# A change to a kernel

A Trainium2 kernel in Tile. Each change is traced through the code before it is run; then its result is given, and at the end why.

## The inputs

From the reference program:

~~~python
D_MODEL = 2048
BATCH = 1
SEQ = 256
DEPTH = 2
N_EVEN = (DEPTH + 1) // 2
N_ODD = DEPTH // 2
A_HEAD_DIM = 64
A_HEADS = D_MODEL // 128
A_KV_HEADS = A_HEADS // 8
A_WIDTH = A_HEADS * A_HEAD_DIM
A_KV_WIDTH = A_KV_HEADS * A_HEAD_DIM
WINDOW = 128
A_BLOCK = 128
ROPE_THETA = 10000.0
B_HEAD_DIM = 128
B_HEADS = (D_MODEL // 2) // B_HEAD_DIM
B_WIDTH = B_HEADS * B_HEAD_DIM
B_CHUNK = 16
LB_FLOOR = 1e-30
C_HEAD_DIM = 128
C_HEADS = D_MODEL // C_HEAD_DIM
C_WIDTH = C_HEADS * C_HEAD_DIM
C_BLOCK = 128
EVEN_SPLITS = [A_WIDTH, A_KV_WIDTH, A_KV_WIDTH, A_WIDTH, B_WIDTH, B_WIDTH, B_WIDTH, B_WIDTH]
EVEN_IN = sum(EVEN_SPLITS)
EVEN_MIX = A_WIDTH + B_WIDTH
ODD_IN = 4 * C_WIDTH
EPS = 1e-6
HEAD_DIM = 128
N_HEADS = D_MODEL // HEAD_DIM
BRANCH_WIDTH = N_HEADS * HEAD_DIM
DSWA_PATTERNS = ((128, 1), (512, 4), (2048, 16))
N_GROUPS = 3
DSWA_QBLOCK = 128
MOBA_BLOCK = 256
MOBA_TOPK = 3
MOBA_QCHUNK = 16
N_MIXERS = 2
N_A = (DEPTH + 1) // 2
N_B = DEPTH // 2
NEG = -1e30
def setup_inputs(seed=0):
    out = dict(first_inputs(seed))
    for name, value in second_inputs(seed + 1).items():
        if name != "x":
            out[name + "_2"] = value
    return out
def setup_inputs(seed=0):
    import zlib
    import numpy as np
    out = dict(_drawn_inputs(seed))
    spreads = {}
    factors = {'ln_even': 4.323,
     'q_norm_a': 8.0,
     'k_norm_a': 8.0,
     'sinks_a': 8.0,
     'g_norm_b': 6.285,
     'ln_odd': 5.235,
     'norm_w_2': 8.0,
     'mod_b_2': 5.685,
     'final_norm_w_2': 2.843}
    for name, (base, spread) in spreads.items():
        noise = np.random.default_rng([zlib.crc32(name.encode()), seed]).standard_normal(out[name].shape)
        drawn = base * np.exp(spread * noise) if base else spread * noise
        out[name] = __import__('jax').numpy.asarray(drawn.astype(out[name].dtype))
    for name, factor in factors.items():
        out[name] = (out[name] * factor).astype(out[name].dtype)
    return out
~~~

## The kernel

This version passes the check below. Parts that the changes do not touch are left out, as marked.

~~~python
from collections import deque
from contextlib import ExitStack
import numpy as np
import concourse.bass as bass
import concourse.tile as tile
from concourse import mybir
from concourse._compat import with_exitstack
F32 = mybir.dt.float32
F32R = mybir.dt.float32r
I32 = mybir.dt.int32
AF = mybir.ActivationFunctionType
ALU = mybir.AluOpType
AX = mybir.AxisListType
D = 2048
NT = 256
NKC = 16
EPS = 1e-6
NEG = -1e30
RAW_B, HI_B, LO_B = 4, 5, 4
PAGE_B, T2_B = 10, 10
C_ID, C_ONE, C_NONE, C_NU, C_LT, C_LE, C_LET, C_GTT, C_COS, C_SIN = (
    0, 128, 256, 384, 512, 640, 768, 896, 1024, 1088)
C_W = 1152
L_W = 1536
def _consts():
    i = np.arange(128)
    cp = np.zeros((128, C_W), np.float32)
    cp[:, C_ID:C_ID + 128] = np.eye(128)
    cp[:, C_ONE:C_ONE + 128] = 1.0
    cp[:, C_NONE:C_NONE + 128] = -1.0
    cp[:, C_NU:C_NU + 128] = -(i[:, None] > i[None, :]).astype(np.float32)
    cp[:, C_LT:C_LT + 128] = i[:, None] < i[None, :]
    cp[:, C_LE:C_LE + 128] = i[None, :] <= i[:, None]
    cp[:, C_LET:C_LET + 128] = i[:, None] <= i[None, :]
    cp[:, C_GTT:C_GTT + 128] = i[:, None] > i[None, :]
    half = 32
    inv = (1.0 / (np.float32(10000.0) ** (np.arange(half, dtype=np.float32) / np.float32(half))))
    ang = np.arange(NT, dtype=np.float32)[:, None] * inv.astype(np.float32)[None, :]
    cos = np.cos(ang).astype(np.float32).reshape(2, 128, half).transpose(1, 0, 2)
    sin = np.sin(ang).astype(np.float32).reshape(2, 128, half).transpose(1, 0, 2)
    cp[:, C_COS:C_COS + 64] = cos.reshape(128, 64)
    cp[:, C_SIN:C_SIN + 64] = sin.reshape(128, 64)
    ce = np.zeros((128, L_W), np.float32)
    for l in range(7):
        m = 1 << l
        same = (i[:, None] // (2 * m)) == (i[None, :] // (2 * m))
        ok = same & ((i[:, None] // m) % 2 == 0) & ((i[None, :] // m) % 2 == 1)
        ce[:, l * 128:(l + 1) * 128] = ok
    cd = np.zeros((128, L_W), np.float32)
    t = np.arange(NT)
    dist = t[:, None] - t[None, :]
    for g, ok in enumerate([(dist >= 0) & (dist <= 128), (dist >= 0) & (dist % 4 == 0),
                            (dist >= 0) & (dist % 16 == 0), dist >= 0]):
        dm = np.where(ok, dist, 1e33).astype(np.float32)
        cd[:, g * 384:g * 384 + 128] = dm[:128, :128]
        cd[:, g * 384 + 128:g * 384 + 384] = dm[128:, :]
    return cp, ce, cd
class Act:
    def __init__(self):
        self.hi = [None] * 4
        self.lo = [None] * 4
class Chunk:
    def __init__(self, w, c0, n, mode="x", bm=False, done=None, done_b=None, kind="in"):
        self.w, self.c0, self.n, self.mode, self.bm = w, c0, n, mode, bm
        self.done, self.done_b, self.kind = done, done_b, kind
        self.ps = None
        self.pieces = []
        self.started = set()
class Raw:
    def __init__(self, kind, src, k, n):
        self.kind, self.src, self.k, self.n = kind, src, k, n
        self.t = None
        self.left = 0
class Piece:
    def __init__(self, raw, k0, nk, n, kc0):
        self.raw, self.k0, self.nk, self.n, self.kc0 = raw, k0, nk, n, kc0
        self.hi = self.lo = None
class ModUnit:
    def __init__(self, raw, part, col, kg, j):
        self.raw, self.part, self.col, self.kg, self.j = raw, part, col, kg, j
@with_exitstack
def two_stacks_kernel(ctx: ExitStack, tc: tile.TileContext, A, out, layers="EODM"):
    nc = tc.nc
    V, S, G, PE = nc.vector, nc.scalar, nc.gpsimd, nc.tensor
    P = lambda **k: ctx.enter_context(tc.tile_pool(**k))
    p_c = P(name="c", bufs=1)
    p_act = P(name="act", bufs=12)
    p_raw = P(name="raw", bufs=RAW_B)
    p_hi = P(name="whi", bufs=HI_B)
    p_lo = P(name="wlo", bufs=LO_B)
    p_pg = P(name="pg", bufs=PAGE_B)
    p_t2 = P(name="t2", bufs=T2_B)
    p_sm = P(name="sm", bufs=40)
    p_ps = P(name="ps", bufs=2, space=bass.MemoryType.PSUM)
    p_pb = P(name="pb", bufs=4, space=bass.MemoryType.PSUM)
    p_dr = P(name="dr", bufs=1, space=bass.MemoryType.DRAM)
    def page(n="pg"):
        return p_pg.tile([128, 1024], F32, tag="pg", name=n)
    def t2(n="t2", dt=F32):
        return p_t2.tile([128, 512], dt, tag="t2", name=n)
    def sm(n="sm"):
        return p_sm.tile([128, 16], F32, tag="sm", name=n)
    def bank(n="bk"):
        return p_pb.tile([128, 512], F32, tag="b", name=n)
    def act32r(n):
        return p_act.tile([128, 4, 256], F32R, tag="a", name=n)
    def mm(o, l, r, start=True, stop=True, **k):
        PE.matmul(o, l, r, start=start, stop=stop, skip_group_check=True, **k)
    def tr(o, i):
        PE.transpose(o, i, ident)
    def act(o, i, f, **k):
        S.activation(o, i, f, **k)
    def tt(o, a, b, op):
        V.tensor_tensor(o, a, b, op=op)
    def ts(o, a, s1, s2, op0, op1=None):
        if op1 is None:
            V.tensor_scalar(o, a, s1, None, op0=op0)
        else:
            V.tensor_scalar(o, a, s1, s2, op0=op0, op1=op1)
    def stt(o, a, s, b, op0, op1):
        V.scalar_tensor_tensor(o, a, s, b, op0=op0, op1=op1)
    MUL, ADD, SUB, MAX, MIN = ALU.mult, ALU.add, ALU.subtract, ALU.max, ALU.min
    x = p_c.tile([128, 2, D], F32, name="x")
    cp = p_c.tile([128, C_W], F32, name="cp")
    mh = p_c.tile([128, 16], F32, name="mh")
    cs = p_c.tile([128, 16], F32, name="cs")
    x1 = p_c.tile([1, 128], F32, name="x1")
    cr = p_c.tile([128, 2], F32R, name="cr")
    ident = cp[:, C_ID:C_ID + 128]
    ones = cp[:, C_ONE:C_ONE + 128]
    pri, bg = deque(), deque()
    width = [2]
    def adv(g):
        try:
            next(g)
            return True
        except StopIteration:
            return False
    def pump(npri=1):
        for _ in range(npri):
            if pri and not adv(pri[0]):
                pri.popleft()
        for g in list(bg)[:width[0]]:
            if not adv(g):
                bg.remove(g)
    def flush_pri():
        while pri:
            if not adv(pri[0]):
                pri.popleft()
    def flush_until(cond, what):
        n = 0
        while not cond():
            pump()
            n += 1
            assert n < 4000, what
    units = deque()
    raws = deque()
    live_raw = [0]
    n_hi, n_lo = [0], [0]
    hi_ptr = deque()
    def dma_ahead(most=RAW_B):
        while raws and live_raw[0] < most:
            r = raws.popleft()
            r.t = p_raw.tile([128, 2048], F32, tag="r", name="raw")
            nc.sync.dma_start(r.t.rearrange("p (k n) -> p k n", n=r.n), r.src)
            live_raw[0] += 1
    def raw_done(r):
        r.left -= 1
        if r.left == 0:
            live_raw[0] -= 1
    def split_hi():
        while hi_ptr and n_hi[0] < HI_B and hi_ptr[0].raw.t is not None:
            p = hi_ptr.popleft()
            p.hi = p_hi.tile([128, 1024], F32R, tag="h", name="whi")
            act(p.hi, p.raw.t[:, p.k0 * p.n:(p.k0 + p.nk) * p.n], AF.Copy)
            n_hi[0] += 1
    def split_lo(maxmod=2):
        nm = 0
        while units:
            u = units[0]
            if u.raw.t is None:
                return
            if isinstance(u, ModUnit):
                if nm >= maxmod:
                    return
                nm += 1
                mod_unit(u)
            else:
                if n_lo[0] >= LO_B or u.hi is None:
                    return
                u.lo = p_lo.tile([128, 1024], F32R, tag="l", name="wlo")
                V.tensor_sub(u.lo, u.raw.t[:, u.k0 * u.n:(u.k0 + u.nk) * u.n], u.hi.bitcast(F32))
                n_lo[0] += 1
            units.popleft()
            raw_done(u.raw)
            dma_ahead()
    def ahead():
        split_hi()
        split_lo()
        dma_ahead()
        split_hi()
    def release(p):
        p.hi = p.lo = None
        n_hi[0] -= 1
        n_lo[0] -= 1
    mod_acc = {}
    mod_row = {}
    def mod_unit(u):
        key = (u.part, u.col)
        src = u.raw.t[:, u.j * 512:(u.j + 1) * 512]
        kc = u.kg * 4 + u.j
        if kc == 0:
            mod_acc[key] = t2("macc")
            ts(mod_acc[key], src, cs[:, 0:1], None, MUL)
        else:
            stt(mod_acc[key], src, cs[:, kc:kc + 1], mod_acc[key], MUL, ADD)
        if kc == NKC - 1:
            bg.appendleft(mod_fin(key))
    def mod_fin(key):
        (i, p), col = key
        acc = mod_acc.pop(key)
        c0 = p * D + col * 512
        r = t2("mrow")
        G.dma_start(r[0:1, :], A["mod_b_2"][i, c0:c0 + 512].unsqueeze(0))
        nw = None
        if p == 1:
            nw = t2("mnw")
            G.dma_start(nw[0:1, :], A["norm_w_2"][i, col * 512:(col + 1) * 512].unsqueeze(0))
        hi, lo = t2("mhi", F32R), t2("mlo", F32R)
        yield
        act(hi, acc, AF.Copy)
        yield
        V.tensor_sub(lo, acc, hi.bitcast(F32))
        yield
        yield
        bk = bank("mb")
        mm(bk[0:1, :], cr[:, 0:1], hi, stop=False)
        mm(bk[0:1, :], cr[:, 0:1], lo, start=False)
        tt(r[0:1, :], r[0:1, :], bk[0:1, :], ADD)
        if p == 1:
            yield
            stt(r[0:1, :], r[0:1, :], 1.0, nw[0:1, :], ADD, MUL)
        if col == 0:
            mod_row[i, p] = p_dr.tile([D], F32, name=f"mod{i}{p}")
        G.dma_start(mod_row[i, p][col * 512:(col + 1) * 512].unsqueeze(0), r[0:1, :])
    def mod_units(parts):
        us = []
        for part in parts:
            i, p = part
            wv = A["mod_w_2"][i].rearrange("(p k) n -> p k n", k=16)
            for col in range(4):
                for kg in range(4):
                    c0 = p * D + col * 512
                    r = Raw("m", wv[:, kg * 4:kg * 4 + 4, c0:c0 + 512], 4, 512)
                    r.left = 4
                    for j in range(4):
                        us.append(ModUnit(r, part, col, kg, j))
        return us
    def silu_gen(ps, dst, after=None):
        a = dst
        act(a, ps, AF.Abs)
        yield
        act(a, a, AF.Exp, scale=-1.0)
        yield
        act(a, a, AF.Ln, bias=1.0)
        yield
        stt(a, ps, 0.0, a, MIN, SUB)
        yield
        act(a, a, AF.Exp)
        yield
        tt(a, a, ps, MUL)
        if after is not None:
            after()
    def silu2_gen(ps, dst):
        act(dst, ps, AF.Tanh, scale=0.5)
        yield
        stt(dst, dst, 1.0, ps, ADD, MUL)
    class Norm:
        def __init__(self, s_src, sh_src=None):
            self.s_src, self.sh_src = s_src, sh_src
            self.ss = None
            self.xs = [None] * 4
            self.sb = {}
            self.idx = [0, 0]
            self.h = {}
            self.r = {}
            self.sh = None
            self.ht = Act()
        def prefetch(self, c0, n):
            t = t2("sb")
            G.dma_start(t[:, 0:n], self.s_src()[c0:c0 + n].partition_broadcast(128))
            self.sb[c0] = t
        def load_shift(self):
            if self.sh_src is not None:
                self.sh = [page("sh"), page("sh")]
                for k in range(2):
                    G.dma_start(self.sh[k], self.sh_src()[k * 1024:(k + 1) * 1024].partition_broadcast(128))
        def chunk(self, c0, n, bs, last=True):
# ... lines 299 to 302 left out
            if self.xs[q] is None:
                self.xs[q] = p_act.tile([128, 2, 512], F32, tag="a", name="xs")
            o = c0 - q * 512
            for b in bs:
                j = t2("junk")
                act(j[:, 0:n], x[:, b, c0:c0 + n], AF.Square,
                    accum_out=self.ss[:, b * 8 + self.idx[b]:b * 8 + self.idx[b] + 1])
# ... lines 310 to 317 left out
        def rstd(self, b):
            r = sm("rstd")
            V.tensor_reduce(r[:, 0:1], self.ss[:, b * 8:b * 8 + 8], axis=AX.X, op=ADD)
            ts(r[:, 0:1], r[:, 0:1], 1.0 / D, EPS, MUL, ADD)
            G.tensor_tensor(r[:, 1:2], r[:, 0:1], mh[:, 0:1], op=ALU.pow)
            self.r[b] = r[:, 1:2]
        def hq(self, b):
            self.h[b] = [page("h"), page("h")]
            for q in range(4):
                o = self.h[b][q // 2][:, (q % 2) * 512:(q % 2) * 512 + 512]
                if self.sh is not None:
                    stt(o, self.xs[q][:, b, :], self.r[b],
                        self.sh[q // 2][:, (q % 2) * 512:(q % 2) * 512 + 512], MUL, ADD)
                else:
                    ts(o, self.xs[q][:, b, :], self.r[b], None, MUL)
# ... lines 333 to 346 left out
    def yT_gen(pg, q, gate=None):
        Y = yt[0]
# ... lines 349 to 351 left out
        yield
        yv = pg.rearrange("p (b f) -> p b f", b=2)
        Y.hi[q] = hi = act32r("yhi")
        lo = act32r("ylo")
        for k2 in range(2):
            bk = bank("yT")
            for k in range(2):
                for b in range(2):
                    kc = k2 * 2 + k
                    tr(bk[:, (k * 2 + b) * 128:(k * 2 + b + 1) * 128], yv[:, b, kc * 128:(kc + 1) * 128])
            bv = bk.rearrange("p (k t) -> p k t", k=2)
            act(hi[:, k2 * 2:k2 * 2 + 2, :], bv, AF.Copy)
# ... lines 364 to 366 left out
    def yS_gen(pg, q, gate=None):
        Y = yt[0]
        yield
        while gate is not None and not gate():
            yield
        Y.hi[q] = hi = act32r("yhi")
        lo = act32r("ylo")
        src = pg.rearrange("p (k t) -> p k t", k=4)
        act(hi, src, AF.Copy)
        yield
        V.tensor_sub(lo, src, hi.bitcast(F32))
        Y.lo[q] = lo
    def v3(ps):
        return ps.rearrange("p (b f) -> p b f", b=2)
    def ev_T(ps, scale, dst):
        t = page("qkT")
        act(t, ps, AF.Copy, scale=scale)
        dst.append(t.rearrange("p (h t) -> p h t", h=4))
        yield
    def ev_copy(ps, dst):
        t = page("v")
        act(t, ps, AF.Copy)
        dst.append(t.rearrange("p (b f) -> p b f", b=2))
        yield
    def then(gen, f):
        yield from gen
        f()
    def ev_silu(ps, dst, view):
        t = page("sg")
        yield from silu_gen(ps, t)
        dst.append(t.rearrange(view, h=4))
    def ev_silu2(ps, dst, view):
        t = page("sg")
        yield from silu2_gen(ps, t)
        dst.append(view(t))
    def layer_E():
        cl = p_c.tile([128, L_W], F32, tag="cl", name="cl")
        W = A["w_in_even"][0]
        tb = p_pg.tile([128, 1024], F32, tag="pg", name="ropetab")
        ms = p_t2.tile([128, 512], F32, tag="t2", name="emisc")
        gn = ms[:, 0:128]
        qw, kw = ms[:, 128:192], ms[:, 192:256]
        sinkb = ms[:, 256:272]
        lb = ms[:, 272:280]
        lbt = ms[:, 280:288]
        colA = ms[:, 288:296]
        colC = ms[:, 296:304]
        colCA = ms[:, 304:312]
        col1 = ms[:, 312:320]
        colk = ms[:, 320:328]
        cos = cp[:, C_COS:C_COS + 64].rearrange("p (b f) -> p b f", b=2)
        sin = cp[:, C_SIN:C_SIN + 64].rearrange("p (b f) -> p b f", b=2)
        tabs = []
        def load():
            nc.sync.dma_start(cl, A["const_e"])
            G.dma_start(qw, A["q_norm_a"][0].partition_broadcast(128))
            G.dma_start(kw, A["k_norm_a"][0].partition_broadcast(128))
            G.dma_start(sinkb, A["sinks_a"][0].partition_broadcast(128))
            G.dma_start(gn, A["g_norm_b"][0].partition_broadcast(128))
            G.dma_start(lbt, A["lower_bounds"][0].rearrange("(h p) -> p h", p=128))
        def prepare():
            for k, (w, sc) in enumerate([(qw, 0.125), (kw, 1.0)]):
                Ct = tb[:, k * 256:k * 256 + 128].rearrange("p (b f) -> p b f", b=2)
                St = tb[:, k * 256 + 128:k * 256 + 256].rearrange("p (b f) -> p b f", b=2)
                w1 = w[:, None, 0:32].to_broadcast([128, 2, 32])
                w2 = w[:, None, 32:64].to_broadcast([128, 2, 32])
                stt(Ct[:, :, 0:32], cos, sc, w1, MUL, MUL)
                stt(Ct[:, :, 32:64], cos, sc, w2, MUL, MUL)
                stt(St[:, :, 0:32], sin, -sc, w2, MUL, MUL)
                stt(St[:, :, 32:64], sin, sc, w1, MUL, MUL)
                tabs.append((Ct, St))
            tt(lb, lbt, lbt, SUB)
            act(lb, lb, AF.Exp)
            V.reciprocal(colA, lb)
            tt(lb, lb, colA, MUL)
            tt(lb, lb, lb, SUB)
            ts(col1, lb, -1.0, 1.0, MUL, ADD)
# ... lines 444 to 477 left out
        def ev_kv(ps):
            prepare()
            yield
            pv = v3(ps)
            st["v"] = va = t2("va").rearrange("p (b f) -> p b f", b=2)[:, :, 0:128]
            act(va, pv[:, :, 128:256], AF.Copy)
            kz = page("kz").rearrange("p (v z t) -> p v z t", v=2, z=2)
            G.memset(kz, 0.0)
            akr = t2("akr").rearrange("p (b v z d) -> p b v z d", b=2, v=2, z=2)
            yield from rope(pv[:, :, 0:128], 2, tabs[1], akr[:, :, :, 0, :])
            for b in range(2):
# ... lines 489 to 518 left out
        def ev_g(ps, c):
            t = page("ag")
            yield from silu_gen(ps, t)
            while st["ny", c] < 4:
                yield
            y = st.pop(("y", c)).rearrange("p b f -> p (b f)")
            tt(y, y, t, MUL)
            bg.appendleft(yT_gen(y, c, gate=late))
        def pair(c, p):
# ... lines 528 to 532 left out
            mm(Yb[:, 0:256], qT[:, p, 128:256], kz[:, c, :, 0:128])
            s = t2("s")
            G.memset(s[:, 0:256], NEG)
            act(s[:, 256:512], Yb[:, 0:256], AF.Copy)
# ... lines 537 to 553 left out
            yield
            tt(l[:, 0:4], l[:, 0:4], l[:, 8:12], ADD)
            V.reciprocal(l[:, 4:8], l[:, 0:4])
            yield
            bk = bank("pT")
            for k in range(4):
                tr(bk[:, k * 128:(k + 1) * 128], s4[:, k, :])
            pT = page("pT")
            act(pT[:, 0:256], bk[:, 0:256], AF.Copy)
            b2 = bk[:, 256:512].rearrange("p (z i) -> p z i", z=2)
            for o, cm in ((256, C_LET), (512, C_GTT)):
                tt(pT[:, o:o + 256].rearrange("p (z i) -> p z i", z=2), b2,
                   cp[:, None, cm:cm + 128].to_broadcast([128, 2, 128]), MUL)
            yield
            yield
            ob = bank("oA")
            v0, v1 = va[:, 0, c * 64:c * 64 + 64], va[:, 1, c * 64:c * 64 + 64]
            for z in range(2):
                mm(ob[:, z * 64:z * 64 + 64], pT[:, z * 128:(z + 1) * 128], v0)
                mm(ob[:, 128 + z * 64:192 + z * 64], pT[:, 256 + z * 128:384 + z * 128], v1, stop=False)
                mm(ob[:, 128 + z * 64:192 + z * 64], pT[:, 512 + z * 128:640 + z * 128], v0, start=False)
            yield
            for b in range(2):
                tt(y[:, b, p * 128:(p + 1) * 128].rearrange("p (z d) -> p z d", z=2),
                   ob[:, b * 128:(b + 1) * 128].rearrange("p (z d) -> p z d", z=2),
                   l[:, 4 + 2 * b:6 + 2 * b, None].to_broadcast([128, 2, 64]), MUL)
            st["ny", c] += 1
            if st["ny", c] == 4:
                st.pop(("q", c))
        def ev_f(ps, hf):
            a, b1, n = page("fa"), page("fb"), page("fn")
            act(a, ps, AF.Abs)
            yield
            act(a, a, AF.Exp, scale=-1.0)
            yield
            act(a, a, AF.Ln, bias=1.0)
            yield
            stt(b1, ps, 0.0, a, MIN, SUB)
            stt(n, ps, 0.0, a, MAX, ADD)
            yield
            act(n, n, AF.Exp, scale=-1.0)
            for h in range(4):
                c = hf * 4 + h
                act(a[:, h * 256:(h + 1) * 256], b1[:, h * 256:(h + 1) * 256], AF.Abs, bias=colCA[:, c:c + 1])
            yield
            act(a, a, AF.Exp, scale=-1.0)
            for h in range(4):
                c = hf * 4 + h
                w = slice(h * 256, (h + 1) * 256)
                ts(n[:, w], n[:, w], col1[:, c:c + 1], colk[:, c:c + 1], MUL, ADD)
                ts(b1[:, w], b1[:, w], colC[:, c:c + 1], colA[:, c:c + 1], ADD, MAX)
            yield
            act(a, a, AF.Ln, bias=1.0)
            yield
            tt(b1, b1, a, ADD)
            st["lf", hf], st["k", hf] = b1, n
        def ev_bq(ps, hf):
            t = page("bq")
            yield from silu_gen(ps, t)
            st["bq", hf] = t
            bg.append(levels(hf))
        def ev_bi(ps, hf):
            t = page("bi")
            act(t, ps, AF.Copy)
            st["bi", hf] = t.rearrange("p (b f) -> p b f", b=2)
            yield
        def ev_bg(ps, hf):
            t = page("bg")
            yield from silu_gen(ps, t)
            t4 = t.rearrange("p (g d) -> p g d", d=128)
            tt(t4, t4, gn[:, None, :].to_broadcast([128, 8, 128]), MUL)
            st["bg", hf] = t.rearrange("p (b f) -> p b f", b=2)
        def levels(hf):
            q, k, Pp = st.pop(("bq", hf)), st.pop(("k", hf)), st.pop(("lf", hf))
            Sp = page("S")
            G.memset(Sp, 0.0)
            Ad = [t2("A0"), t2("A1")]
            h4 = lambda a: a.rearrange("p (h t) -> p h t", h=4)
            yield
            yield
            for b in range(2):
                bk = bank("dg")
                for h in range(4):
                    w = slice(b * 128, (b + 1) * 128)
                    mm(bk[:, h * 128:(h + 1) * 128], h4(k)[:, h, w], h4(q)[:, h, w])
                tt(h4(Ad[b]), h4(bk), ident[:, None, :].to_broadcast([128, 4, 128]), MUL)
            yield
            vw = lambda a, m: a.rearrange("p (n z m) -> p n z m", z=2, m=m)
            def expo(l):
                m = 1 << l
                E = page("E")
                act(vw(E, m)[:, :, 1, :], vw(Pp, m)[:, :, 1, :], AF.Exp)
                act(vw(E, m)[:, :, 0, :], vw(Sp, m)[:, :, 0, :], AF.Exp)
                return E
            def factors(l, E):
                m = 1 << l
                vE, vP, vS = vw(E, m), vw(Pp, m), vw(Sp, m)
                if l < 7:
                    nb = 512 // m
                    tt(vS[:, :, 0, :], vS[:, :, 0, :], vP[:, :, 1, m - 1:m].to_broadcast([128, nb, m]), ADD)
                    tt(vP[:, :, 1, :], vP[:, :, 1, :], vP[:, :, 0, m - 1:m].to_broadcast([128, nb, m]), ADD)
                tt(vE[:, :, 1, :], vE[:, :, 1, :], vw(q, m)[:, :, 1, :], MUL)
                tt(vE[:, :, 0, :], vE[:, :, 0, :], vw(k, m)[:, :, 0, :], MUL)
            def products(l, E):
                if l < 7:
                    for b in range(2):
                        bk = bank("lv")
                        w = slice(b * 128, (b + 1) * 128)
                        for h in range(4):
                            mm(bk[:, h * 128:(h + 1) * 128], h4(E)[:, h, w], h4(E)[:, h, w])
                        V.copy_predicated(
                            h4(Ad[b]),
                            cl[:, None, l * 128:(l + 1) * 128].bitcast(I32).to_broadcast([128, 4, 128]), h4(bk))
                else:
                    bk = bank("lv")
                    for h in range(4):
                        mm(bk[:, h * 128:(h + 1) * 128], h4(E)[:, h, 0:128], h4(E)[:, h, 128:256])
                    act(Ax, bk, AF.Copy)
            Ax = t2("A01")
            E = expo(0)
            yield
            factors(0, E)
            yield
            for l in range(1, 8):
                En = expo(l)
                yield
                products(l - 1, E)
                factors(l, En)
                E = En
                yield
            del En
            yield
            products(7, E)
            del E, Sp, Pp, q, k
            while ("bi", hf) not in st:
                yield
            yield
            v = st.pop(("bi", hf))
            os_ = []
            for b in range(2):
                bk = bank("oB")
                for h in range(4):
                    w = slice(h * 128, (h + 1) * 128)
                    mm(bk[:, w], Ad[b][:, w], v[:, b, w], stop=(b == 0))
                    if b == 1:
                        mm(bk[:, w], Ax[:, w], v[:, 0, w], start=False)
                o = t2("oB")
                act(o, bk, AF.Copy)
                os_.append(o)
            yield
            r = sm("rB")
            for b in range(2):
                sq = t2("sqB")
                act(sq, os_[b], AF.Square)
                V.tensor_reduce(r[:, b * 4:b * 4 + 4], h4(sq), axis=AX.X, op=ADD)
            ts(r[:, 0:8], r[:, 0:8], 1.0 / 128, EPS, MUL, ADD)
            r2 = sm("rB2")
            G.tensor_tensor(r2[:, 0:8], r[:, 0:8], mh[:, 0:8], op=ALU.pow)
            while ("bg", hf) not in st:
                yield
            yield
            sg = st.pop(("bg", hf))
            y = page("yb")
            yv = y.rearrange("p (b f) -> p b f", b=2)
            for b in range(2):
                tt(h4(os_[b]), h4(os_[b]), r2[:, b * 4:b * 4 + 4, None].to_broadcast([128, 4, 128]), MUL)
# ... lines 720 to 735 left out
    def layer_O():
        W = A["w_in_odd"][0]
        def head(st, h):
# ... lines 739 to 741 left out
            mm(z[:, 256:384], kT[:, h, 128:256], qT[:, h, 128:256])
            a = t2("oa")[:, 0:384]
            z = z[:, 0:384]
            act(a, z, AF.Abs)
            act(a, a, AF.Exp, scale=-1.0)
            act(a, a, AF.Ln, bias=1.0)
            yield
            nl = t2("onl")[:, 0:384]
            ls = t2("ols")[:, 0:384]
            stt(nl, z, 0.0, a, MAX, ADD)
            stt(ls, z, 0.0, a, MIN, SUB)
# ... lines 753 to 780 left out
        def start(st):
            st["yp"] = page("yO")
            st["y"] = st["yp"].rearrange("p (h t) -> p h t", h=4)
            for h in range(4):
                bg.append(head(st, h))
# ... lines 786 to 795 left out
    def add512(ch, W, c0, first, f, mode="x"):
        if not first:
            ch.append(Chunk(W, c0, 512, mode, False, done=f))
            return
        ch.append(Chunk(W, c0, 256, "x", True, done=lambda ps: None))
        a = ch[-1]
        ch.append(Chunk(W, c0 + 256, 256, "x", False, done=f))
        ch[-1].join = a
    def layer_DM(which):
        W = A["a_w_in_2"][0] if which == "D" else A["b_w_in_2"][0]
        NG = 3 if which == "D" else 1
        view = lambda a: a.rearrange("p (b f) -> p b f", b=2) if NG == 3 else a.rearrange("p (h t) -> p h t", h=4)
        cl_h = []
        def setup():
            if which == "D" or "D" not in layers:
                t = p_c.tile([128, L_W], F32, tag="cl", name="cld")
                nc.sync.dma_start(t, A["const_d"])
                cl_h.append(t)
                dm_const[:] = [t]
            else:
                cl_h.append(dm_const[0])
        def head(st, tri, g, h):
# ... lines 818 to 823 left out
            mm(sp[:, 128:384], qT[:, h, 128:256], kT[:, h, :])
            s = t2("sD")
            stt(s[:, 0:384], dm, -slope, sp[:, 0:384], MUL, ADD)
            yield
# ... lines 828 to 850 left out
            for k in range(3):
                tr(pb[:, k * 128:(k + 1) * 128], s[:, k * 128:(k + 1) * 128])
            pT = t2("pTD")
            act(pT[:, 0:384], pb[:, 0:384], AF.Copy)
            yield
# ... lines 856 to 899 left out
        def start(st, tri, g):
            if g == 0:
                st["yp"] = page("yD")
                st["o"] = view(st["yp"])
            for h in range(4):
                bg.append(head(st, tri, g, h))
# ... lines 906 to 923 left out
    def late():
        return late_flag[0]
    def out_chunks(w, gate, nxt):
        ch = []
        for c0, n in ((0, 512), (512, 512), (1024, 512), (1536, 256), (1792, 256)):
            bm = c0 == 1792
            def evac(ps, bs, c0=c0, n=n, bm=bm):
                pv = v3(ps)[:, :, 0:n]
                gb = gates.pop(c0) if gate is not None and bs[-1] == 1 else gates.get(c0)
                if gate is not None:
# ... lines 934 to 938 left out
                    else:
                        b = bs[0]
                        tmp = t2("gx")[:, 0:n]
                        tt(tmp, pv[:, b, :], gb[:, 0:n], MUL)
                        tt(x[:, b, c0:c0 + n], x[:, b, c0:c0 + n], tmp, ADD)
                else:
                    if len(bs) == 2:
                        tt(x[:, :, c0:c0 + n], x[:, :, c0:c0 + n], pv, ADD)
                    else:
                        b = bs[0]
                        tt(x[:, b, c0:c0 + n], x[:, b, c0:c0 + n], pv[:, b, :], ADD)
                if not bm:
                    yield
                nxt.chunk(c0, n, bs)
                if bm:
                    nxt.rstd(bs[0])
                    if final[0]:
                        store(nxt, bs[0])
                    else:
                        nxt.hq(bs[0])
            k = Chunk(w, c0, n, "x", bm, kind="out")
            k.evac = evac
            if bm:
                def done_b(ps, b, evac=evac):
                    flush_pri()
                    for _ in evac(ps, [b]):
                        pass
                k.done_b = done_b
                k.done = lambda ps: None
            else:
                k.done = lambda ps, evac=evac: pri.append(evac(ps, [0, 1]))
            ch.append(k)
        return ch
    final = [False]
    gates = {}
    def store(nn, b):
        ov = out[0].rearrange("(b p) f -> p b f", p=128)
        for q in range(4):
            o = t2("fo")
            ts(o, nn.xs[q][:, b, :], nn.r[b], None, MUL)
            nc.sync.dma_start(ov[:, b, q * 512:(q + 1) * 512], o)
    korder = {"E": (2, 3, 0, 1), "O": (0, 1, 2, 3), "D": (0, 1, 2, 3), "M": (0, 1, 2, 3)}
    def make_pieces(c, order=(0, 1, 2, 3)):
        wv = c.w.rearrange("(k p) n -> p k n", p=128)
        rk = 4 if c.n == 512 else 8
        starts = [q * 4 for q in order] if rk == 4 else [order[0] // 2 * 8, order[2] // 2 * 8]
        for r0 in starts:
            r = Raw("w", wv[:, r0:r0 + rk, c.c0:c.c0 + c.n], rk, c.n)
            r.left = 2
            for j in range(2):
                c.pieces.append(Piece(r, j * rk // 2, rk // 2, c.n, r0 + j * rk // 2))
        c.k_first, c.k_last = c.pieces[0].kc0, c.pieces[-1].kc0 + c.pieces[-1].nk - 1
        return c.pieces
    lay = {"E": layer_E, "O": layer_O, "D": lambda: layer_DM("D"), "M": lambda: layer_DM("M")}
    row = lambda k: (lambda: mod_row[k])
    norm_of = {
        "E": lambda: Norm(lambda: A["ln_even"][0]),
        "O": lambda: Norm(lambda: A["ln_odd"][0]),
        "D": lambda: Norm(row((0, 1)), row((0, 0))),
        "M": lambda: Norm(row((1, 1)), row((1, 0))),
        "F": lambda: Norm(lambda: A["final_norm_w_2"]),
    }
    w_out = {"E": A["w_out_even"][0], "O": A["w_out_odd"][0], "D": A["a_w_out_2"][0], "M": A["b_w_out_2"][0]}
    gate_of = {"E": None, "O": None, "D": (0, 2), "M": (1, 2)}
    mods = {"E": [(0, 1)], "O": [(0, 0)], "D": [(0, 2), (1, 1), (1, 0)], "M": [(1, 2)]}
    with tc.manual_schedule():
        S.preload_act_table_set("natural_log_exp_and_others")
        V.memset(mh, -0.5)
        xv = A["x"][0].rearrange("(b p) f -> p b f", p=128)
        def load_x(b):
            for k in range(2):
                nc.sync.dma_start(x[:, b, k * 1024:(k + 1) * 1024], xv[:, b, k * 1024:(k + 1) * 1024])
        plans = []
        norms = [norm_of[l]() for l in layers] + [norm_of["F"]()]
        for li, l in enumerate(layers):
            ch, setup = lay[l]()
            oc = out_chunks(w_out[l], gate_of[l], norms[li + 1])
            ws = []
            for c in ch:
                ws += make_pieces(c)
            mu = mod_units(mods[l]) if set(layers) & set("DM") else []
            seq, k = [], 0
            span = max(1, len(ws) - 16)
            for j, p in enumerate(ws):
                seq.append(p)
                while k < len(mu) and 16 + k * (span - 16) / len(mu) <= j:
                    seq.append(mu[k])
                    k += 1
            seq += mu[k:]
            po = [make_pieces(c, korder[l]) for c in oc]
            oseq = po[0][:6] + po[1][:6] + po[0][6:] + po[1][6:] + po[2] + po[3] + po[4]
            seq += oseq
            plans.append((l, ch, setup, oc, po))
            seen = set()
            for u in seq:
                units.append(u)
                if isinstance(u, Piece):
                    hi_ptr.append(u)
                if id(u.raw) not in seen:
                    seen.add(id(u.raw))
                    raws.append(u.raw)
        def silu_c():
            G.dma_start(cs, A["c_2"][0].rearrange("(p k) -> p k", k=16))
            yield
            e1, e2 = sm("c1"), sm("c2")
            act(e1, cs, AF.Abs)
            act(e1, e1, AF.Exp, scale=-1.0)
            act(e1, e1, AF.Ln, bias=1.0)
            yield
            stt(e2, cs, 0.0, e1, MIN, SUB)
            act(e2, e2, AF.Exp)
            yield
            tt(cs, cs, e2, MUL)
        norm = norms[0]
        lnr = [page("lnr"), page("lnr")]
        for k in range(2):
            S.dma_start(lnr[k][0:1, :], norm.s_src()[k * 1024:(k + 1) * 1024].unsqueeze(0))
        V.memset(x1, 1.0)
        load_x(0)
        nc.sync.dma_start(cp, A["const_p"])
        dma_ahead(2)
        load_x(1)
        dma_ahead()
        act(cr, cp[:, C_ONE:C_ONE + 2], AF.Copy)
        lnp = p_ps.tile([128, 1024], F32, tag="m", name="lnb")
        for q in range(4):
            bk = lnp[:, q * 512:(q + 1) * 512] if q < 2 else bank("lnb")
            norm.sb[q * 512] = bk
            mm(bk, x1, lnr[q // 2][0:1, (q % 2) * 512:(q % 2) * 512 + 512])
        del lnr, bk, lnp
        def norm_x(b):
            for c0 in range(0, D, 512):
                norm.chunk(c0, 512, [b])
            norm.rstd(b)
            norm.hq(b)
        norm_x(0)
        def mm_step(c, p, bs, act_, kcs=None):
            flush_until(lambda: (split_hi(), split_lo(), dma_ahead(), p.lo is not None)[-1], "split")
            if c.ps is None:
                while len(pri) > 1 and getattr(c, "join", None) is None:
                    pump()
                c.ps = c.join.ps if getattr(c, "join", None) is not None else \
                    p_ps.tile([128, 1024], F32, tag="m", name="ps")
                c.off = 256 if getattr(c, "join", None) is not None else 0
            hi = p.hi.rearrange("p (k n) -> p k n", n=p.n)
            lo = p.lo.rearrange("p (k n) -> p k n", n=p.n)
            for k in range(p.nk):
                kc = p.kc0 + k
                ah, al = act_.hi[kc // 4][:, kc % 4, :], act_.lo[kc // 4][:, kc % 4, :]
                if c.mode == "x":
                    pv = c.ps.rearrange("p (b f) -> p b f", b=2)
                    for b in bs:
                        o = pv[:, b, c.off:c.off + c.n]
                        w = slice(b * 128, (b + 1) * 128)
                        st_ = kc == c.k_first
                        mm(o, ah[:, w], hi[:, k, :], start=st_, stop=False)
                        mm(o, ah[:, w], lo[:, k, :], start=False, stop=False)
                        mm(o, al[:, w], hi[:, k, :], start=False, stop=kc == c.k_last)
                else:
                    pv = c.ps.rearrange("p (f t) -> p f t", f=4)
                    for f in range(4):
                        w = slice(f * 128, (f + 1) * 128)
                        st_ = kc == c.k_first and f % 2 == 0
                        mm(pv[:, f, :], hi[:, k, w], ah, start=st_, stop=False)
                        mm(pv[:, f, :], hi[:, k, w], al, start=False, stop=False)
                        mm(pv[:, f, :], lo[:, k, w], ah, start=False, stop=kc == c.k_last)
        for li, (l, ch, setup, oc, po) in enumerate(plans):
            norm, nxt = norms[li], norms[li + 1]
            width[0] = 3 if l == "E" else 2
            yt[0] = Act()
            late_flag[0] = False
            if setup is not None:
                setup()
            for ci, c in enumerate(ch):
                if c.bm:
                    ht = norm.ht
                    if li == 0:
                        for q in range(3):
                            norm.T(0, q, ht)
                            ahead()
                        norm_x(1)
                        norm.sb.clear()
                    hooks = {(0, 0): [(0, 3)], (0, 3): [(1, 0)], (1, 0): [(1, 1)], (1, 1): [(1, 2)], (1, 2): [(1, 3)]}
                    for b in range(2):
                        for j, p in enumerate(c.pieces):
                            for tb_, tq in hooks.get((b, j), []):
                                norm.T(tb_, tq, ht)
                            mm_step(c, p, [b], ht)
                            if b == 1:
                                release(p)
                            ahead()
                            pump()
                    norm.h.clear()
                    norm.sh = None
                    norm.xs = None
                else:
                    for j, p in enumerate(c.pieces):
                        mm_step(c, p, [0, 1], ht)
                        release(p)
                        if ci == len(ch) - 1:
                            q = p.kc0 // 4
                            if p.kc0 + p.nk == (q + 1) * 4:
                                ht.hi[q] = ht.lo[q] = None
                                if q == 1:
                                    late_flag[0] = True
                        ahead()
                        pump()
# ... lines 1146 to 1154 left out
            def prefetch(c):
                if gate_of[l] is not None:
                    t = t2("gate")
                    G.dma_start(t[:, 0:c.n], mod_row[gate_of[l]][c.c0:c.c0 + c.n].partition_broadcast(128))
                    gates[c.c0] = t
                nxt.prefetch(c.c0, c.n)
            def need(q):
                flush_until(lambda: yt[0].lo[q] is not None, f"y{q}")
            def run(c, ps_, bs=(0, 1), rel=True):
                for p in ps_:
                    need(p.kc0 // 4)
                    mm_step(c, p, bs, yt[0])
                    if rel:
                        release(p)
                    ahead()
                    pump()
# ... lines 1171 to 1203 left out
_INS = ['x', 'ln_even', 'w_in_even', 'q_norm_a', 'k_norm_a', 'sinks_a', 'lower_bounds', 'g_norm_b', 'w_out_even',
        'ln_odd', 'w_in_odd', 'w_out_odd', 'c_2', 'norm_w_2', 'mod_w_2', 'mod_b_2', 'a_w_in_2', 'a_w_out_2',
        'b_w_in_2', 'b_w_out_2', 'final_norm_w_2']
def kernel(**inputs):
    import concourse.bacc as _bacc
    import concourse.tile as _tile
    from concourse import mybir as _mybir
    from concourse.bass_utils import run_bass_kernel_spmd as _run
# ... lines 1212 to 1215 left out
    for name, a in src.items():
        arrays[f"in_{name}_dram"] = a
        aps[name] = nc.dram_tensor(f"in_{name}_dram", a.shape, _mybir.dt.from_np(a.dtype), kind="ExternalInput").ap()
    o = nc.dram_tensor("out_0_dram", (1, NT, D), F32, kind="ExternalOutput").ap()
# ... lines 1220 to 1224 left out
~~~

## The check

Each version is built for the chip and then run in the instruction-level simulator with its race detector on. The run must end, and the outputs must be finite and agree with the reference within bounds. A version can fail by a data race, a semaphore race, a deadlock, NaN or inf, wrong values, a read of memory that it has not written, or a refusal by the build. The simulator fills memory that was never written with NaN and refuses most reads of bytes that still belong to an earlier tile. Tile gives a tile its slot at its first write; tiles of one tag take their slots in the order in which the code first writes them, while other ready work may be reordered; a deadlock over slots is found when the kernel is built.

## Change 1, to the kernel above

~~~diff
--- before.py
+++ after.py
@@ -18,6 +18,7 @@
 NEG = -1e30
 RAW_B, HI_B, LO_B = 4, 5, 4
 PAGE_B, T2_B = 10, 10
+WIDTH = {"E": 3, "O": 3, "D": 3, "M": 3}
 C_ID, C_ONE, C_NONE, C_NU, C_LT, C_LE, C_LET, C_GTT, C_COS, C_SIN = (
     0, 128, 256, 384, 512, 640, 768, 896, 1024, 1088)
 C_W = 1152
@@ -589,6 +590,7 @@
             act(a, a, AF.Ln, bias=1.0)
             yield
             stt(b1, ps, 0.0, a, MIN, SUB)
+            yield
             stt(n, ps, 0.0, a, MAX, ADD)
             yield
             act(n, n, AF.Exp, scale=-1.0)
@@ -629,6 +631,7 @@
             G.memset(Sp, 0.0)
             Ad = [t2("A0"), t2("A1")]
             h4 = lambda a: a.rearrange("p (h t) -> p h t", h=4)
+            yield
             yield
             yield
             for b in range(2):
@@ -678,6 +681,7 @@
                 En = expo(l)
                 yield
                 products(l - 1, E)
+                yield
                 factors(l, En)
                 E = En
                 yield
@@ -1104,7 +1108,7 @@
                         mm(pv[:, f, :], lo[:, k, w], ah, start=False, stop=kc == c.k_last)
         for li, (l, ch, setup, oc, po) in enumerate(plans):
             norm, nxt = norms[li], norms[li + 1]
-            width[0] = 3 if l == "E" else 2
+            width[0] = WIDTH[l]
             yt[0] = Act()
             late_flag[0] = False
             if setup is not None:
~~~

### Trace

1. The hunks, in the diff's order.
   - `WIDTH = {...: 3}`: a new host-side dictionary.
   - `ev_f`: a `yield` between the writes of `b1` and `n` (pages; reads `ps`, tag `m`).
   - `levels`: a third `yield` before the `dg` banks, with `Sp` (page) and `Ad` (two t2) held.
   - `levels` loop: a `yield` between `products(l - 1, E)` and `factors(l, En)`, with pages `En`, `Pp`, `Sp`, `q`, `k` held.
   - `width[0] = WIDTH[l]`: E stays 3; O, D and M go from 2 to 3, which touches tags `t2` (10), `pg` (10) and `b` (4).

2. Names and operands. `layers="EODM"` and all four keys exist, so no lookup fails. No instruction or operand is new. The change only moves the places where generators are interleaved.

3. Does the new yield in `ev_f` lose `ps` or `a`? `n` reads `ps` and `a` one pump later. Both stay referenced by the generator frame, and nothing in `ev_f` overwrites `a` before `act(a[...], b1[...], AF.Abs...)`, which comes after `n`. The value is unchanged. The cost is that a chunk's `m` buffer (of two) and the pages are held one pump longer.

4. Does the yield in the `levels` loop break data order? `products` reads `E`; `factors(l, En)` then updates `Sp` and `Pp`, which `expo(l)` has already read. Another `levels` has its own tiles. For l=1, l=4 and l=7 the order stays expo, products, factors, and each `bk` in `products` is consumed before the yield. The arithmetic is intact, and Tile's semaphores order the accesses.

5. Length of `levels`. Before the change, the advances up to `del E, Sp, Pp, q, k` pass 2 yields, 1 after `dg`, 1 after `expo(0)`, 1 after `factors(0, E)`, 14 in the loop and 1 after `del En`: 20. Now they pass 3+1+1+1+21+1 = 28. A 512-column chunk has 4 raws of 2 pieces, so 8 pumps. The pages of one half are held for a full chunk more.

6. Page count. Inside the loop one `levels` holds `q`, `k`, `Pp`, `Sp`, `E`, `En`: 6. `ev_bi` adds one and `ev_bg` one, both kept in `st` until `levels` pops them: 8. `kz`, if the A heads are still to come, makes 9, and `tb` with the rope tables makes 10. If the next `ev_f` starts then, its `fa`, `fb`, `fn` would exceed 10. Its start is set by the chunk list, which is left out. If the order were f, q, i, g, the next `ev_f` would begin about 24 pumps after the q chunk, and `levels` about 5 after it. The old release is at about 25, the new one at about 33. That removes what little room there was, but the order is not printed.

7. What happens at an eleventh page? Tiles of one tag are first written in code order under `tc.manual_schedule()`. The eleventh write waits for a slot whose last reader, such as `factors` of a suspended `levels`, stands later in the same code order, on the Vector or Scalar stream. The Trainium skill states that those queues are strict FIFO. That is a cycle, found at build.

8. Width 3 in O. `start` appends four heads. Each first advance writes `oa` and takes a bank; the second writes `onl` and `ols`. In lockstep, three heads hold 3 banks of 4, then up to 9 t2 tiles if `a` is counted. `a` has its last printed read at `ls`, leaving at least `onl` and `ols` for each head, provided the unseen lines use them. Meanwhile `mod_unit` holds one `macc`, and `mod_fin`, put first by `bg.appendleft`, holds acc, `mrow`, `mhi`, `mlo`: 5 in all. With three started heads parked: 5+6 = 11 > 10. With width 2, at most two heads start before the accumulator generator displaces one: 5+4 = 9. The lines where heads drop their tiles are left out, so the coincidence is not proved.

9. D and M. A head holds `sD` and later `pTD`; D also has `mnw` in `mod_fin` for part (1,1), so that side holds 6 with the next `macc`. Three heads with `sD` make 9. That is one below the limit, perhaps with banks `sp` held across a yield by three heads.

10. Weighing. Data order and values survive. No slot budget was raised, while two edits lengthen and widen the holding of pages, t2 tiles and banks. The most probable first failure is a slot cycle found at build, by the pages in E or the t2 tiles in O. The left-out chunk order and head bodies keep it short of certain.

Verdict before the run: it deadlocks (chance of passing: 23 in 100).

### Result

The version deadlocked.

~~~text
DeadlockException: Deadlock detected!
Tile fb_1650 (needed by I-1774, InstTensorScalarPtr from kernel.py::122) is waiting for a slot of tag 'pg' of pool 'pg' (bufs=10); all of that tag's slots are held by E_1741, S_1061, bg_1351, bi_1121, bq_961, fa_1649, fb_706, fn_707, kz_467, ropetab_98.
Tile raw_1850 (needed by I-1851, InstDMACopy from kernel.py::166) is waiting for a slot of tag 'r' of pool 'raw' (bufs=4); all of that tag's slots are held by raw_1613, raw_1693, raw_1696, raw_1772.
If the tiles on a line above must be live at the same time, raise bufs= for their tag or give some of them another tag.
  line 1224, in kernel: with _tile.TileContext(nc) as tc:
~~~

## Trying a fix

Step 6 found it: `fb_1650` belongs to the second `ev_f`, while `bq_961`, `fb_706`, `fn_707`, `S_1061` and `E_1741` belong to the first `levels`. The seven loop yields caused the delay. Later `E` pages must precede `fb`; two more pages (8192 bytes) would hardly fit.

~~~diff
--- before.py
+++ after.py
@@ -682,5 +682,4 @@
                 yield
                 products(l - 1, E)
-                yield
                 factors(l, En)
                 E = En
~~~

Without the seven loop yields, the last `expo` comes about 24 pumps after the q chunk and the release about 27, before the second `fb` at about 28. The other two yields and `WIDTH` stay. The risk is a second fault hidden behind this one: three heads of O, or of D and M, may overfill the ten `t2` slots beside `mod_fin`. Their bodies are partly left out, so the run is close to even. Chance of passing: 48 in 100.

The patched version passed the check.

The run confirms that dropping the loop yield cures the slot fault; the patched version was not run on a chip. It gives up the added interleaving point in the loop of `levels` and keeps the other two yields and width 3. The forecast's doubt about ten `t2` slots did not come true. Its pump counts rest on the left-out chunk order, and the lack of room for more pages was not run.

## Why change 1 failed

By the stated check, a tile takes its slot at its first write, and tiles of one tag are first written in code order. A later `E` page therefore cannot pass a blocked `fb`, while `levels` needs its last `E` page before it can release the others. The message does not say which level `E_1741` belongs to; by the pump counts the last `expo` would come at about pump 30, after `fb` at about 28. By the same counts the `factors` that uses `E_1741` on the Vector engine also stands behind the blocked write, as step 7 has it. The wait of `raw_1850` is not a separate fault: the patch leaves `RAW_B` at 4 and passes. Before the change, the shorter run of `levels` likely freed its pages before the next half wrote `b1`.

On a chip. The build stops while the instructions are being ordered, so no program exists and nothing reaches a chip.

The trace in hindsight. The forecast was right. Steps 5 to 7 decided it: the longer `levels`, the full tag and the wait on later instructions. The counts of 20 and 28 yields recompute. Step 6 guessed the left-out chunk order; the rising tile numbers from `fb_706` to `fa_1649` agree with it. Its tally used `E` and `En`; the message shows one `E` plus `fa`, also ten. Step 1 lists `Ad` as held at the new yield before the `dg` banks, but its two tiles are first written after the `dg` products, so they have no slot there yet.

Step 9's "banks `sp` held across a yield by three heads" is not settled: the last printed read of `sp` is the `stt` before the `yield`, and the lines that follow are left out.

Steps 8 and 9 rest on left-out head lines. The patched version keeps width 3 with ten `t2` slots and four banks and passes, so their feared overflow does not deadlock there.

To carry over. When yields are added to a generator that holds tiles of a shared tag, count its advances up to the release against the pumps before the next generator's first write of that tag, and list the holders at that write.
